# A change to a kernel

A Trainium2 kernel in Tile. Each change is traced through the code before it is run; then its result is given, and at the end why.

## The inputs

From the reference program:

~~~python
D_MODEL = 1024
BATCH = 1
SEQ = 1024
DEPTH = 1
DSA_PATTERNS = ((128, 1), (512, 4), (2048, 16))
DSA_GROUPS = 3
DSA_HEADS = 8
DSA_HEAD_DIM = 64
DSA_WIDTH = DSA_HEADS * DSA_HEAD_DIM
DSA_BLOCK = 128
ROPE_THETA = 10000.0
GDN_HEADS = 8
GDN_KEY_DIM = 64
GDN_VAL_DIM = 64
GDN_K_WIDTH = GDN_HEADS * GDN_KEY_DIM
GDN_V_WIDTH = GDN_HEADS * GDN_VAL_DIM
GDN_CONV = 4
GDN_CHUNK = 64
NORM_EPS = 1e-6
IN_SIZES = (
    DSA_GROUPS * 3 * DSA_WIDTH,
    DSA_WIDTH,
    2 * GDN_K_WIDTH + GDN_V_WIDTH,
    GDN_V_WIDTH,
    GDN_HEADS,
    GDN_HEADS,
    D_MODEL,
    D_MODEL,
)
IN_WIDTH = sum(IN_SIZES)
kernel_name = 'hybrid_dilated_attn_gated_deltanet_block'
_drawn_inputs = setup_inputs
def setup_inputs(seed: int = 0) -> dict:
    key = jax.random.key(seed)
    ks = jax.random.split(key, 12)
    f32 = jnp.float32
    x = jax.random.normal(ks[0], (BATCH, SEQ, D_MODEL), f32)
    norm_w = 1.0 + 0.05 * jax.random.normal(ks[1], (DEPTH, D_MODEL), f32)
    w_in = jax.random.normal(ks[2], (DEPTH, D_MODEL, IN_WIDTH), f32) * D_MODEL ** -0.5
    conv_w = jax.random.normal(ks[3], (DEPTH, GDN_CONV, 2 * GDN_K_WIDTH + GDN_V_WIDTH), f32) * GDN_CONV ** -0.5
    a_log = jnp.log(jax.random.uniform(ks[4], (DEPTH, GDN_HEADS), f32, 1.0, 16.0))
    dt_bias = 0.5 * jax.random.normal(ks[5], (DEPTH, GDN_HEADS), f32)
    gdn_norm_w = 1.0 + 0.05 * jax.random.normal(ks[6], (DEPTH, GDN_VAL_DIM), f32)
    w_up_a = jax.random.normal(ks[7], (DEPTH, DSA_WIDTH, D_MODEL), f32) * DSA_WIDTH ** -0.5
    w_up_b = jax.random.normal(ks[8], (DEPTH, GDN_V_WIDTH, D_MODEL), f32) * GDN_V_WIDTH ** -0.5
    w_out = jax.random.normal(ks[9], (DEPTH, D_MODEL, D_MODEL), f32) * D_MODEL ** -0.5
    final_norm_w = 1.0 + 0.05 * jax.random.normal(ks[10], (D_MODEL,), f32)
    return {'x': x, 'norm_w': norm_w, 'w_in': w_in, 'conv_w': conv_w, 'a_log': a_log,
            'dt_bias': dt_bias, 'gdn_norm_w': gdn_norm_w, 'w_up_a': w_up_a, 'w_up_b': w_up_b,
            'w_out': w_out, 'final_norm_w': final_norm_w}
def setup_inputs(seed=0):
    import zlib
    import numpy as np
    out = dict(_drawn_inputs(seed))
    spreads = {}
    factors = {'gdn_norm_w': 3.654}
    for name, (base, spread) in spreads.items():
        noise = np.random.default_rng([zlib.crc32(name.encode()), seed]).standard_normal(out[name].shape)
        drawn = base * np.exp(spread * noise) if base else spread * noise
        out[name] = jnp.asarray(drawn.astype(out[name].dtype))
    for name, factor in factors.items():
        out[name] = (out[name] * factor).astype(out[name].dtype)
    return out
~~~

## The kernel

This version passes the check below. Parts that the changes do not touch are left out, as marked.

~~~python
from contextlib import ExitStack
import numpy as np
import concourse.bass as bass
import concourse.tile as tile
from concourse import mybir
from concourse._compat import with_exitstack
F32 = mybir.dt.float32
F16 = mybir.dt.float16
BF16 = mybir.dt.bfloat16
AF = mybir.ActivationFunctionType
ALU = mybir.AluOpType
AX = mybir.AxisListType
PSUM = bass.MemoryType.PSUM
S = 1024
# ... lines 15 to 43 left out
def hybrid_block(ctx: ExitStack, tc: tile.TileContext, A):
    nc = tc.nc
    V, SC, PE, GP = nc.vector, nc.scalar, nc.tensor, nc.gpsimd
    def STT(out, in0, scalar, in1, op0, op1, eng=None):
        (eng or V).scalar_tensor_tensor(out, in0, scalar, in1, op0=op0, op1=op1)
    def TT(out, in0, in1, op, eng=None):
        (eng or V).tensor_tensor(out, in0, in1, op)
# ... lines 51 to 53 left out
    def bank(tag, bufs):
        return ps.tile([128, 512], F32, name=f"ps_{tag}", tag=tag, bufs=bufs)
    start = [ctx.enter_context(ExitStack()) for _ in range(2)]
    wst = ctx.enter_context(tc.tile_pool(name="wst", bufs=1))
    sp = start[0].enter_context(tc.tile_pool(name="start", bufs=1))
# ... lines 59 to 77 left out
    ident = part(128)
    normw = part(KT)
    later = part(128)
    upto = part(128)
# ... lines 82 to 88 left out
    gnw = part(1)
# ... lines 90 to 99 left out
    V.tensor_scalar(nw16, normw, H_SCALE, None, op0=ALU.mult)
    first = base.tile([128, 1], F32, name="first")
    SC.activation(first, epsc, AF.Sqrt)
    def load_w(src, c, n=256, eng=None):
# ... lines 104 to 112 left out
    def mm3_steps(out, w, mov, ks=range(KT), first=True, last=True):
# ... lines 114 to 116 left out
        for i, k in enumerate(ks):
            PE.matmul(out, lhsT=wh(k), rhs=mh(k), start=first and i == 0, stop=False, skip_group_check=True)
            PE.matmul(out, lhsT=wh(k), rhs=ml(k), start=False, stop=False, skip_group_check=True)
            PE.matmul(out, lhsT=wl(k), rhs=mh(k), start=False, stop=last and i == len(ks) - 1,
                      skip_group_check=True)
# ... lines 122 to 125 left out
    def proj(w, ct, hf, out):
        hi, lo = w
        p = bank("mm", 3)
        cs, ts = slice(ct * 128, ct * 128 + 128), slice(hf * 512, hf * 512 + 512)
# ... lines 130 to 136 left out
    class Feed:
# ... lines 138 to 140 left out
        def add(self, name, src, gen):
            self.units.append((name, src, gen))
        def later(self, n, fn):
# ... lines 144 to 155 left out
        def prefetch(self, i, at):
            if i < len(self.units) and i not in self.w:
                self.w[i] = unit_tiles()
                self.fetch(self.units[i][1], self.w[i], at)
        def step(self):
# ... lines 161 to 169 left out
            if self.left == 0:
                assert next(self.cur, "end") == "end"
                self.done.add(self.units[len(self.done)][0])
# ... lines 173 to 192 left out
    def add_squares(i, acc, c):
        eng = GP
        for k in (4 * c, 4 * c + 2):
            dst = acc if k == 0 else sp.tile([128, 2, 256], F32, name="sq", tag="sq", bufs=2)
            SC.activation(dst, xs[i][:, k:k + 2], AF.Square)
            if k:
                TT(acc, acc, dst, ALU.add, eng)
        if c:
            TT(acc[:, 0], acc[:, 0], acc[:, 1], ALU.add, eng)
    def new_acc(i):
        return xt[:, i, 0:512].rearrange("p (a b) -> p a b", a=2)
    def rstd(i, acc):
        pr = bank("G", 2)
        for tt in range(2):
            PE.matmul(pr[:, tt:tt + 1], lhsT=acc[:, 0, tt * 128:tt * 128 + 128], rhs=ones[:, 0:1],
                      start=(tt == 0), stop=True, skip_group_check=True)
        r = rr[:, 2 * i:2 * i + 2]
        SC.activation(r, pr[:, 0:2], AF.Sqrt, bias=epsc, scale=1.0 / D)
        V.reciprocal(r, r)
        TT(diag, ident[:, None, :].to_broadcast([128, 2, 128]), r[:, :, None].to_broadcast([128, 2, 128]), ALU.mult)
    def spread(i):
        pb = bank("G", 2)
        PE.matmul(pb[:, :256], lhsT=ones, rhs=diag.rearrange("p a b -> p (a b)"), start=True, stop=True)
        return pb
    def scale_x(i, pb, c, eng=None):
        for k in range(4 * c, 4 * c + 4):
            x = xs[i][:, k]
            STT(x, x, nw16[:, k:k + 1], pb[:, :256], ALU.mult, ALU.mult, eng)
    def split_h(i, c, n=4):
        for k in range(4 * c, 4 * c + 4, n):
            x, hl = xs[i][:, k:k + n], [h[:, k:k + n, i * 256:i * 256 + 256] for h in (h_hi, h_lo)]
            SC.copy(hl[0], x)
            TT(hl[1], x, hl[0], ALU.subtract)
    def quarter(p, w, ct, i):
        cs, ts = slice(ct * 128, ct * 128 + 128), slice(i * 256, i * 256 + 256)
        mm3(p[:, i % 2 * 256:i % 2 * 256 + 256], (lambda k: w[0][:, k, cs], lambda k: w[1][:, k, cs]),
            (lambda k: h_hi[:, k, ts], lambda k: h_lo[:, k, ts]), first=(i % 2 == 0))
    def rstd_rows(t):
        for c in range(2):
            junk = sp.tile([128, 2, 256], F32, name="sq", tag="sq", bufs=2).rearrange("p a b -> p (a b)")
            SC.activation(junk, xt[:, t, 512 * c:512 * c + 512], AF.Square, accum_out=ss[:, 2 * t + c:2 * t + c + 1])
        s0, s1 = ss[:, 2 * t:2 * t + 1], ss[:, 2 * t + 1:2 * t + 2]
        SC.activation(s0, s0, AF.Identity, bias=epsc, scale=1.0 / D)
        SC.activation(s1, s1, AF.Sqrt, bias=s0, scale=1.0 / D)
        V.reciprocal(s1, s1)
    def scale_rows(t):
        for c in range(2):
            x, n = xt[:, t, 512 * c:512 * c + 512], nwr[:, 512 * c:512 * c + 512]
            STT(x, x, ss[:, 2 * t + 1:2 * t + 2], n, ALU.mult, ALU.mult)
    def turn_rows(t):
        pts = [bank("G", 2), bank("G", 2)]
        for k in range(KT):
            PE.transpose(pts[k // 4][:, k % 4 * 128:k % 4 * 128 + 128], xt[:, t, 128 * k:128 * k + 128], ident)
        return pts
    def split_rows(t, pts, cs=(0, 1)):
        for c in cs:
# ... lines 249 to 251 left out
            STT(lo, p, H_SCALE, hi, ALU.mult, ALU.subtract)
    def rows_product(ps_, w, t, c):
        ts = slice(t * 128, t * 128 + 128)
        for a, b in ((0, h_hi), (0, h_lo), (1, h_hi)):
            for ct in range(2):
                for k in range(4 * c, 4 * c + 4):
                    PE.matmul(ps_[ct][:, ts], lhsT=w[a][:, k, ct * 128:ct * 128 + 128], rhs=b[:, k, ts],
                              start=(a == 0 and b is h_hi and t == 0 and k == 0), stop=(a == 1 and k == KT - 1),
                              skip_group_check=True)
    src = [A["w"][att_unit(2, 0, i)] for i in range(2)]
    w_first = [unit_tiles(), unit_tiles()]
    stage = [load_w(src[0], c, eng=nc.sync) for c in range(2)]
# ... lines 264 to 267 left out
    stage += [load_w(src[1], c, eng=nc.sync) for c in range(2)]
# ... lines 269 to 272 left out
    qk = [[bank("mm", 3), bank("mm", 3)], [bank("S", 2), bank("S", 2)]]
    ss = base.tile([128, 8], F32, name="ss0")
    with tc.manual_schedule(engines={nc.vector.engine, nc.scalar.engine}):
# ... lines 276 to 280 left out
        V.tensor_scalar(wq[0][:, 0:4], stage[0], W_SCALE, None, op0=ALU.mult)
# ... lines 282 to 333 left out
        V.tensor_copy(hide_b, hide64)
        V.tensor_copy(ident_b, ident)
        V.tensor_scalar(cw, convw, 0.5 * P_SCALE, None, op0=ALU.mult)
        q = [bank("mm", 3), bank("O", 1)]
        for ct in range(2):
            quarter(q[ct], wq, ct, 2)
# ... lines 340 to 343 left out
    def new_oT(br, ct, pool):
        n = 2 if ct < 2 else 3
        oT[br, ct] = pool.tile([128, S], F32, name=f"oT{br}{ct}", tag=f"oT{br}{n}", bufs=n)
    dram = {}
    for g in (1, 2):
        for hs in range(2):
            dram[g, hs] = tc.dram_tile([S, 264], F32, name=f"og{g}{hs}")
    kp_ = ctx.enter_context(ExitStack())
    kp = kp_.enter_context(tc.tile_pool(name="keys", bufs=1, side="right"))
    kT = [kp.tile([128, 16, 64], F32, name=f"kT{c}") for c in range(4)]
# ... lines 354 to 357 left out
    tabs = rp.tile([128, 2, S], F32, name="tabs")
# ... lines 359 to 362 left out
    def rope_evict(p, ct, offset=None):
        with tc.high_priority(offset=offset):
            x = rp.tile([128, 512], F32, name="rx", tag=f"rx{ct}", bufs=2)
            SC.copy(x, p)
        return x
    def rope_half(g, pt, hf, ab, offset=0):
        d = DIL[g]
        ts = slice(hf * 512, hf * 512 + 512)
        with tc.high_priority(offset=offset):
            cos, sin = tabs[:, 0, ts], tabs[:, 1, ts]
            for n, (u, v, op) in (("A", (0, 1, ALU.subtract)), ("B", (1, 0, ALU.add))):
# ... lines 374 to 379 left out
                ov = o.rearrange("p (n r) -> p r n", r=d)
                nn = 512 // d
                dst = [pt[n + x].rearrange("p (r n) -> p r n", r=d)[:, :, hf * nn:hf * nn + nn]
                       for x in "hl"]
                SC.copy(dst[0], ov)
                TT(dst[1], ov, dst[0], ALU.subtract)
    def rope_out(pt, pieces):
        with tc.high_priority():
            for name, dst in pieces:
                for hd in range(4):
                    for o in dst(hd):
                        nc.sync.dma_start(out=o, in_=pt[name][32 * hd:32 * hd + 32])
    def rope_tiles():
        return {n: rp.tile([128, S], F16, name=f"pc{n}", tag=f"pc{n}", bufs=1) for n in ("Ah", "Al", "Bh", "Bl")}
    def rope_unit(g, tiles, what):
        def gen(w):
            pt = rope_tiles()
            pieces = pieces_of(tiles(), what)
            for hf in range(2):
                ab = []
                def out(p):
                    ab.append(rope_evict(p, len(ab)))
                    if len(ab) == 2:
                        rope_half(g, pt, hf, ab)
                        if hf == 1:
                            rope_out(pt, pieces)
                for ct in range(2):
                    yield from proj(w, ct, hf, out)
        return gen
    def rope_first(g, ws, pieces):
        pts = [rope_tiles(), {}]
        for n in "AB":
            both = ap.tile([128, 2, S], F16, name=f"pk{n}", tag="Vh" if n == "A" else "Vl", bufs=2)
            pts[1][n + "h"], pts[1][n + "l"] = both[:, 0], both[:, 1]
        for pt, banks in zip(pts, qk):
            rope_half(g, pt, 0, [rope_evict(p, ct, 0) for ct, p in enumerate(banks)], 0)
        ab = [q, [bank("S", 2), bank("S", 2)]]
        for i, u in ((2, 1), (3, 0), (3, 1)):
            for ct in range(2):
                quarter(ab[u][ct], ws[u], ct, i)
        for pt, banks in zip(pts, ab):
            rope_half(g, pt, 1, [rope_evict(p, ct) for ct, p in enumerate(banks)])
        for pt, pc in zip(pts, pieces):
            rope_out(pt, pc)
    def qk_tiles():
        return (ap.tile([128, 4, S], F16, name="Qs", tag="Qs", bufs=2),
                ap.tile([128, 4, S], F16, name="Ks", tag="Ks", bufs=2),
                ap.tile([128, 4, S], F16, name="Kl", tag="Kl", bufs=2))
# ... lines 428 to 445 left out
    def v_unit(g, tiles):
        def gen(w):
# ... lines 448 to 451 left out
            for jj in range(4):
                p = bank("mm", 3)
                for u in range(2):
                    j = 2 * jj + u
                    for i, _ in enumerate(mm3_steps(
                            p[:, u * 256:u * 256 + 256], (lambda k: tok(g, h_hi, k, j), lambda k: tok(g, h_lo, k, j)),
                            (lambda k: wh[:, k], lambda k: wl[:, k]), first=(u == 0))):
                        if u == 1 and i == KT - 1:
                            with tc.high_priority():
# ... lines 461 to 463 left out
                                STT(vl, p, H_SCALE * P_SCALE, vh, ALU.mult, ALU.subtract)
# ... lines 465 to 468 left out
    def att_run(g, hs, ts, pace):
        Q, K, Kl, Vh, Vl = ts
# ... lines 471 to 477 left out
        def scores(s):
# ... lines 479 to 485 left out
            psc = bank("S", 2)
            ks = slice(kb[0] * 128, kb[0] * 128 + 128 * nk)
            qs = slice(j * 128, j * 128 + 128)
            for u in range(2):
                hd = 2 * u + par
                out = psc[:, u * 256:u * 256 + 128 * nk]
                PE.matmul(out, lhsT=Q[:, hd, qs], rhs=K[:, hd, ks], start=(u == 0), stop=False,
                          skip_group_check=True)
                PE.matmul(out, lhsT=Q[:, hd, qs], rhs=Kl[:, hd, ks], start=False, stop=True,
                          skip_group_check=True)
            P = ap.tile([128, 2, 256], F32, name="sm", tag="sm", bufs=2)
            Ps[s] = P
            for u in range(2):
                hd = 2 * u + par
                with tc.high_priority():
                    V.tensor_tensor_reduce(P[:, u, :128 * nk], psc[:, u * 256:u * 256 + 128 * nk], mask,
                                           -cexp, -NEG, ALU.add, ALU.min, accum_out=osb[:, 256 + hd:257 + hd])
# ... lines 503 to 506 left out
        def turn(s):
            nk = len(blocks(steps[s][0]))
            P = Ps.pop(s)
            pt = bank("G", 2)
            for u in range(2):
                for i in range(nk):
                    c = (u * nk + i) * 128
                    PE.transpose(pt[:, c:c + 128], P[:, u, i * 128:i * 128 + 128], ident)
            n = 256 * nk
            th = ap.tile([128, 512], F16, name="th", tag="th", bufs=2)
            tl = ap.tile([128, 512], F16, name="tl", tag="tl", bufs=2)
            with tc.high_priority():
                SC.copy(th[:, :n], pt[:, :n])
                TT(tl[:, :n], pt[:, :n], th[:, :n], ALU.subtract)
            ths[s] = th, tl
        def values(s):
# ... lines 523 to 525 left out
            th, tl = ths.pop(s)
            if par == 0:
                pos[j] = bank("O", 1)
            po = pos[j]
            for u in range(2):
                hd = 2 * u + par
                out = po[:, hd * 64:hd * 64 + 64]
                vs = slice(hd * 64, hd * 64 + 64)
                for i, b in enumerate(kb):
                    c = slice((u * nk + i) * 128, (u * nk + i) * 128 + 128)
                    PE.matmul(out, lhsT=th[:, c], rhs=Vh[:, b, vs], start=(hd == 0 and i == 0), stop=False,
                              skip_group_check=True)
                    PE.matmul(out, lhsT=th[:, c], rhs=Vl[:, b, vs], start=False, stop=False,
                              skip_group_check=True)
                    PE.matmul(out, lhsT=tl[:, c], rhs=Vh[:, b, vs], start=False, stop=(i == nk - 1),
                              skip_group_check=True)
# ... lines 542 to 544 left out
            SC.copy(osb[:, :256], po[:, :256])
            if g == 1:
                dst = dram[g, hs].rearrange("(n r) c -> r n c", r=4)[j // 2, 128 * (j % 2):128 * (j % 2) + 128]
                nc.scalar.dma_start(out=dst, in_=osb)
# ... lines 549 to 567 left out
    def combine(hs, j, osb):
        rows = slice(j * 128, j * 128 + 128)
        og = ap.tile([128, 2, 264], F32, name="og", tag="og", bufs=2)
        for i, g in enumerate((1, 2)):
            nc.sync.dma_start(out=og[:, i], in_=dram[g, hs][rows])
        md = ap.tile([128, 3, 8], F32, name="md", tag="md", bufs=2)
        V.tensor_copy(md[:, 0], osb[:, 256:264])
        V.tensor_copy(md[:, 1:3], og[:, :, 256:264])
# ... lines 576 to 580 left out
        TT(sml, md[:, :, :4], mx[:, 0:1].to_broadcast([128, 3, 4]), ALU.subtract)
        SC.activation(f, sml, AF.Exp, scale=-1.0)
        TT(sml, f, md[:, :, 4:8], ALU.mult)
        TT(mx[:, 1], sml[:, 0], sml[:, 1], ALU.add)
        TT(mx[:, 1], mx[:, 1], sml[:, 2], ALU.add)
        V.reciprocal(mx[:, 2], mx[:, 1])
        STT(f, f, 1.0 / H_SCALE, mx[:, 2:3].to_broadcast([128, 3, 4]), ALU.mult, ALU.mult)
        def hv(x):
            return x.rearrange("p (h v) -> p h v", v=64)
        for i, src in ((1, og[:, 0, :256]), (2, og[:, 1, :256]), (0, osb[:, :256])):
            TT(hv(src), hv(src), f[:, i, :, None].to_broadcast([128, 4, 64]), ALU.mult)
        acc = ap.tile([128, 256], F32, name="acc", tag="acc", bufs=2)
        TT(acc, og[:, 0, :256], og[:, 1, :256], ALU.add)
        TT(acc, acc, osb[:, :256], ALU.add)
        def turn_out():
            pt = bank("G", 2)
            for c in range(2):
                PE.transpose(pt[:, c * 128:c * 128 + 128], acc[:, c * 128:c * 128 + 128], ident)
            for c in range(2):
                SC.copy(oT["a", 2 * hs + c][:, rows], pt[:, c * 128:c * 128 + 128])
# ... lines 601 to 605 left out
    STT(wbas[:, :, 16:32], wba, W_SCALE, wbas[:, :, 0:16], ALU.mult, ALU.subtract)
# ... lines 607 to 609 left out
    def gate_unit(i, out):
        br, u = ("a", i) if i < 4 else ("b", i - 4)
        def gen(w):
            for c in range(2):
                for hf in range(2):
                    def take(p):
                        with tc.high_priority():
                            out(br, 2 * u + c, hf, p)
                    yield from proj(w, c, hf, take)
        feed.add(("gate", i), A["w"][U_GATE + i], gen)
    def gate_spill(br, dt, hf, p):
        if hf == 0:
            gsp[br, dt] = tc.dram_tile([128, S], F32, name=f"gsp{br}{dt}")
        t = gpool[0].tile([128, 512], F32, name="gst", tag=gpool[1], bufs=2)
        SC.activation(t, p, AF.Tanh, scale=0.5 * P_SCALE)
        nc.sync.dma_start(out=gsp[br, dt][:, hf * 512:hf * 512 + 512], in_=t)
    def gate_keep(pool, tag, bufs):
        def f(br, dt, hf, p):
            if hf == 0:
                sig[br, dt] = pool().tile([128, S], F32, name=f"sg{br}{dt}", tag=tag, bufs=bufs)
            SC.activation(sig[br, dt][:, hf * 512:hf * 512 + 512], p, AF.Tanh, scale=0.5 * P_SCALE)
        return f
    sets = [(g, hs) for g in (2, 1, 0) for hs in range(2)]
    tiles = {}
# ... lines 634 to 639 left out
    for s in sets:
        src = [A["w"][att_unit(*s, i)] for i in range(3)]
        if s != sets[0]:
            feed.add(("q",) + s, src[0], rope_unit(s[0], tiles_of(s), 0))
            feed.add(("k",) + s, src[1], rope_unit(s[0], tiles_of(s), 1))
        feed.add(("v",) + s, src[2], v_unit(s[0], tiles_of(s)))
# ... lines 646 to 661 left out
    pctx = ctx.enter_context(ExitStack())
    pp_ = pctx.enter_context(tc.tile_pool(name="gpre", bufs=1))
    gpool[:] = pp_, "gst"
    def conv_unit(hb, what, dst_of, then=None):
        def gen(w):
            for c in range(2):
                cidx = 4 * what + 2 * hb + c
                dst = dst_of(c)
                last = []
                for hf in range(2):
                    def take(p):
                        with tc.high_priority():
                            xc = pp_.tile([128, 515], F32, name="xc", tag="xc", bufs=2)
                            if hf == 0:
                                V.memset(xc[:, 0:3], 0.0)
                            else:
                                V.tensor_copy(xc[:, 0:3], last[0][:, 512:515])
                            SC.copy(xc[:, 3:515], p)
                            a = pp_.tile([128, 512], F32, name="ca", tag="ca", bufs=2)
                            SC.activation(a, p, AF.Copy, scale=cw[:, cidx, 3:4])
                            for j in (2, 1, 0):
# ... lines 683 to 695 stand in the diff
        conv_unit(hb, 1, lambda c, hb=hb: kT[2 * hb + c])
    ba = pp_.tile([128, 8, 16], F32, name="ba")
    pba = bank("mm", 3)
    for t in range(8):
        tk = slice(t * 128, t * 128 + 128)
        for k in range(KT):
            PE.matmul(pba[:, t * 32:t * 32 + 32], lhsT=h_hi[:, k, tk], rhs=wbas[:, k], start=(t == 0 and k == 0),
                      stop=False, skip_group_check=True)
            PE.matmul(pba[:, t * 32:t * 32 + 16], lhsT=h_lo[:, k, tk], rhs=wbas[:, k, 0:16], start=False,
                      stop=(k == KT - 1), skip_group_check=True)
        feed.tick(1)
# ... lines 707 to 714 stand in the diff
    V.reciprocal(beta, beta)
    TT(gg, ba[:, :, 8:16], dtb[:, None, :].to_broadcast([128, 8, 8]), ALU.add)
    STT(tmpa, gg, -1.0, gg, ALU.mult, ALU.max)
    SC.activation(tmpa, tmpa, AF.Exp, scale=-1.0)
    SC.activation(tmpa, tmpa, AF.Ln, bias=onec)
    STT(gg, gg, 0.0, tmpa, ALU.max, ALU.add)
    ea = pp_.tile([128, 8], F32, name="ea")
# ... lines 722 to 734 stand in the diff
    ones64 = pp_.tile([128, 64], F32, name="ones64")
    V.memset(ones64, 1.0)
# ... lines 737 to 744 stand in the diff
    feed.run(att_run(*sets[-1], tiles[sets[-1]], ATT_PACE_LAST))
    att.close()
    gctx = ctx.enter_context(ExitStack())
    gp = gctx.enter_context(tc.tile_pool(name="gdn", bufs=1, side="right"))
    p2_ = pctx.enter_context(tc.tile_pool(name="gpre2", bufs=1))
    def bc(x, n):
        return x[..., None].to_broadcast(list(x.shape) + [n])
    qT = [gp.tile([128, 16, 64], F32, name=f"qT{c}") for c in range(4)]
    E = [gp.tile([128, 8, 2, 2, 64], F32, name=f"E{hb}") for hb in range(2)]
    MT = [gp.tile([128, 8, 2, 2, 64], F32, name=f"MT{hb}") for hb in range(2)]
    Sb = gp.tile([128, 4, 128], F32, name="Sb")
    GP.memset(Sb, 0.0)
    Rv = gp.tile([128, 8, 8, 64], F32, name="Rv")
    kss = gp.tile([128, 8, 4], F32, name="kss")
    rk = gp.tile([128, 8, 8], F32, name="rk")
# ... lines 760 to 765 stand in the diff
        if post != 1.0:
            V.tensor_scalar(dst, dst, post, None, op0=ALU.mult)
    def heads_h2(x):
        return x.rearrange("p t (q e) -> p t e q", e=2)
    def decay(hb):
        gh = heads_h2(gg[:, :, 4 * hb:4 * hb + 4])
        for t in range(8):
            gm = p2_.tile([128, 2, 2, 64], F32, name="gm", tag="gm", bufs=2)
            TT(gm, bc(gh[:, t], 64), upto64[:, None, None, :].to_broadcast([128, 2, 2, 64]), ALU.mult)
            if t == 0:
                feed.tick(2)
            p = bank("G", 2)
            PE.matmul(p[:, :256], lhsT=later, rhs=gm.rearrange("p a b c -> p (a b c)"), start=True, stop=False)
            PE.matmul(p[:, :256], lhsT=ident_b, rhs=hide_b[:, None, :].to_broadcast([128, 4, 64]),
                      start=False, stop=True)
            SC.activation(E[hb][:, t].rearrange("p a b c -> p (a b c)"), p[:, :256], AF.Exp)
            feed.tick(2)
    kd_d = tc.dram_tile([8, 128, 8, 64], F32, name="kd_d")
    kds = []
    def spill_keys(hb, t0, p):
        hs = slice(4 * hb, 4 * hb + 4)
# ... lines 787 to 789 left out
        with tc.high_priority():
            TT(kd, p.rearrange("p (t h c) -> p t h c", t=2, c=64), bc(eGl[:, t0:t0 + 2, hs], 64), ALU.mult)
        nc.sync.dma_start(out=kd_d[t0:t0 + 2, :, hs].rearrange("t p h c -> p t h c"), in_=kd)
    def sumsq(hb, src, dst, take=None):
        for t0 in range(0, 8, 2):
            p = bank("S", 2)
            for t in (0, 1):
                for c in range(2):
                    o = (2 * t + c) * 128
                    PE.transpose(p[:, o:o + 128],
                                 src[2 * hb + c][:, 2 * (t0 + t):2 * (t0 + t) + 2].rearrange("p c i -> p (c i)"), ident)
            if take:
                take(hb, t0, p)
            with tc.high_priority():
                SC.activation(p, p, AF.Square)
                V.tensor_reduce(dst[:, t0:t0 + 2], p.rearrange("p (t h c) -> p t h c", t=2, c=64), AX.X, ALU.add)
            feed.tick(2)
    def pairs(hb, src, dst):
        for t0 in (0, 4):
            for h2 in range(2):
                p = bank("G", 2)
                rows = slice(64 * h2, 64 * h2 + 64)
                for tt in range(4):
                    for c in range(2):
                        for c2 in range(2):
                            ch = 2 * (t0 + tt) + c2
                            o = (tt * 2 + c) * 64
                            PE.matmul(p[64 * c2:64 * c2 + 64, o:o + 64], lhsT=kT[2 * hb + c][rows, ch],
                                      rhs=src[2 * hb + c][rows, ch], start=(tt == 0 and c == 0), stop=True,
                                      skip_group_check=True)
                fl = lambda x: x[:, t0:t0 + 4, h2].rearrange("p t q i -> p t (q i)")
                with tc.high_priority():
                    TT(fl(dst), p.rearrange("p (t m) -> p t m", t=4), fl(E[hb]), ALU.mult)
                feed.tick(2)
    def keys_side(hb):
        hsl = slice(4 * hb, 4 * hb + 4)
        sumsq(hb, kT, kss, spill_keys)
# ... lines 827 to 832 stand in the diff
        pairs(hb, kT, MT[hb])
        m_d = tc.dram_tile([4, 32, 32, 32], F32, name=f"m_d{hb}")
        for kb in range(4):
            b = kb % 2
            nc.sync.dma_start(out=m_d[kb].rearrange("n j i -> j n i"),
                              in_=MT[hb][32 * kb:32 * kb + 32].rearrange("p t e q i -> p (t e q) i")[:, :, 32 * b:32 * b + 32])
        feed.tick(4)
        pp = bank("G", 2)
        PE.transpose(pp[0:64, 0:128], pack.rearrange("p a t h -> p (a t h)"), ident)
        packT = p2_.tile([64, 128], F32, name="packT", tag="packT", bufs=1)
        SC.copy(packT, pp[0:64, 0:128])
        sc_d = tc.dram_tile([2, 4, 32, 32], F32, name=f"sc_d{hb}")
        for i in range(2):
            nc.sync.dma_start(out=sc_d[i].rearrange("k n i -> n k i"),
                              in_=packT[32 * i:32 * i + 32].rearrange("p (k i) -> p k i", i=32))
        bsc = p2_.tile([128, 2, 32], F32, name="bsc", tag="bsc", bufs=2)
        nc.sync.dma_start(out=bsc, in_=sc_d.rearrange("a k n i -> (k n) a i"))
        return m_d, bsc
    def solve(hb, m_d, bsc):
        As = p2_.tile([128, 32, 32], F32, name="As", tag="As", bufs=1)
        nc.sync.dma_start(out=As.rearrange("p j i -> p (j i)"), in_=m_d.rearrange("k n j i -> (k n) (j i)"))
# ... lines 854 to 856 left out
        GP.memset(X, 0.0)
        GP.memset(X.rearrange("p a b -> p (a b)")[:, ::33], 1.0)
        for k in range(31):
            n = 31 - k
            tmp = p2_.tile([128, 256], F32, name="stmp", tag="stmp", bufs=1)
            tv = tmp[:, :(k + 1) * n].rearrange("p (a b) -> p a b", b=n)
            TT(tv, As[:, k:k + 1, k + 1:].to_broadcast([128, k + 1, n]),
               X[:, :k + 1, k:k + 1].to_broadcast([128, k + 1, n]), ALU.mult)
            TT(X[:, :k + 1, k + 1:], X[:, :k + 1, k + 1:], tv, ALU.subtract)
        T1 = p2_.tile([128, 32, 32], F32, name="T1", tag="As", bufs=1)
        STT(T1, X.rearrange("p j i -> p i j"), -1.0, bsc[:, 1, :, None].to_broadcast([128, 32, 32]),
# ... lines 868 to 873 left out
    def merge(hb, u_d, t_d):
        U = MT[hb]
        T1p = p2_.tile([128, 8, 4, 32], F32, name="T1p", tag="T1p", bufs=1)
        for kb in range(4):
# ... lines 878 to 881 left out
            nc.sync.dma_start(out=U[32 * kb:32 * kb + 32].rearrange("p t e q i -> p (t e q) i")[:, :, 32 * b:32 * b + 32],
                              in_=u_d[kb].rearrange("n j i -> j n i"))
        def left(t):
            py = bank("S", 2)
            for h in range(4):
                for c2 in range(2):
                    r = 64 * c2
                    PE.matmul(py[r + 32:r + 64, h * 32:h * 32 + 32],
                              lhsT=U[r:r + 32, t, h // 2, h % 2, 32:64], rhs=T1p[r:r + 32, t, h],
                              start=(h == 0), stop=True, skip_group_check=True)
            Y = p2_.tile([128, 4, 32], F32, name="Y", tag="Y", bufs=MERGE_LAG + 1)
            bh = brk[:, t, 4 * hb:4 * hb + 4].rearrange("p (q e) -> p e q", e=2)
            for c2 in range(2):
                r = slice(64 * c2 + 32, 64 * c2 + 64)
                with tc.high_priority():
                    TT(Y[r].rearrange("p (e q) i -> p e q i", e=2),
                   py[r, :128].rearrange("p (e q i) -> p e q i", e=2, q=2), bc(bh[r], 32), ALU.mult)
            return Y
        def right(t, Y):
            pu = bank("O", 1)
            for h in range(4):
                for c2 in range(2):
                    r = 64 * c2
                    PE.matmul(pu[r:r + 32, h * 32:h * 32 + 32], lhsT=Y[r + 32:r + 64, h],
                              rhs=U[r + 32:r + 64, t, h // 2, h % 2, 32:64],
                              start=(h == 0), stop=True, skip_group_check=True)
            for c2 in range(2):
                r = slice(64 * c2, 64 * c2 + 32)
                with tc.high_priority():
                    SC.copy(U[r, t, :, :, 32:64], pu[r, :128].rearrange("p (e q i) -> p e q i", e=2, q=2))
# ... lines 912 to 919 left out
    def values(hb):
        def then(c, vT):
            h0 = 4 * hb + 2 * c
            def turn(t0):
                p = bank("O", 1)
                for tt in range(4):
                    PE.transpose(p[:, tt * 128:tt * 128 + 128],
                                 vT[:, 2 * (t0 + tt):2 * (t0 + tt) + 2].rearrange("p c i -> p (c i)"), ident)
                with tc.high_priority():
                    TT(Rv[:, t0:t0 + 4, h0:h0 + 2], p.rearrange("p (t h v) -> p t h v", t=4, v=64),
                       bc(beta[:, t0:t0 + 4, h0:h0 + 2], 64), ALU.mult)
            feed.later(V_LAG, lambda: turn(0))
            feed.later(V_LAG + 3, lambda: turn(4))
        conv_unit(hb, 2, lambda c: p2_.tile([128, 16, 64], F32, name="vT", tag="vT", bufs=2), then)
    for hb in range(2):
        values(hb)
        gate_unit(3 + hb, gate_spill)
    for hb in range(2):
        conv_unit(hb, 0, lambda c, hb=hb: qT[2 * hb + c])
    gate_unit(5, gate_spill)
    side, solved = [], []
    for hb in range(2):
        decay(hb)
    for hb in range(2):
# ... lines 944 to 951 left out
    for hb in range(2):
# ... lines 953 to 957 left out
        pairs(hb, qT, E[hb])
        sumsq(hb, qT, rq[:, :, 4 * hb:4 * hb + 4])
    feed.until(("gate", 5))
    assert not feed.late
    at, U = E, MT
    pctx.close()
    cctx = ctx.enter_context(ExitStack())
    cp = cctx.enter_context(tc.tile_pool(name="chain", bufs=1, side="right"))
    fp = ctx.enter_context(tc.tile_pool(name="fin", bufs=1))
    fpb = ctx.enter_context(tc.tile_pool(name="finb", bufs=1))
    osp = {}
    zs = {}
    def z_unit(br, u, take):
        def gen(w):
            for c in range(2):
                for hf in range(2):
                    def out(p):
                        take(br, 2 * u + c, hf, p)
                    yield from proj(w, c, hf, out)
        feed.add(("z", br, u), A["w"][U_Z + 2 * (br == "b") + u], gen)
    def z_silu(out, p):
        with tc.high_priority():
            th = fp.tile([128, 512], F32, name="zt", tag="zt", bufs=1)
            SC.activation(th, p, AF.Tanh, scale=0.5 * P_SCALE)
            STT(out, th, 1.0, p, ALU.add, ALU.mult)
    def z_now(br, ct, hf, p):
        ts = slice(hf * 512, hf * 512 + 512)
        gate = fp.tile([128, 512], F32, name="zs", tag="zs", bufs=2)
        z_silu(gate, p)
        STT(gate, gate, 0.5 * P_SCALE * H_SCALE, oT[br, ct][:, ts], ALU.mult, ALU.mult)
        if hf == 0:
            pool, n = (o2, 2) if ct in (1, 2) else (o3, 3)
            osp[br, ct] = pool.tile([128, 2, S], F16, name=f"os{br}{ct}", tag=f"oT{br}{n}", bufs=n)
        n = osp[br, ct]
        SC.copy(n[:, 0, ts], gate)
        TT(n[:, 1, ts], gate, n[:, 0, ts], ALU.subtract)
    def z_keep(br, ct, hf, p):
        if hf == 0:
            zs[ct] = fpb.tile([128, S], F32, name=f"zb{ct}", tag="oTb", bufs=5)
        z_silu(zs[ct][:, hf * 512:hf * 512 + 512], p)
    for u in range(2):
        z_unit("a", u, z_now)
    for u in range(2):
        z_unit("b", u, z_keep)
    gpool[:] = fp, "gst"
# ... lines 1003 to 1048 stand in the diff
                    TT(Sb[e, :, e], Sb[e, :, e], pS[e, :256].rearrange("p (c v) -> p c v", v=64), ALU.add)
# ... lines 1050 to 1068 stand in the diff
    for hf in range(2):
# ... lines 1070 to 1078 stand in the diff
            sc = 0.5 * P_SCALE * H_SCALE
            SC.activation(n[:, 0, ts], zs[ct][:, ts], AF.Copy, scale=sc)
            STT(n[:, 1, ts], zs[ct][:, ts], sc, n[:, 0, ts], ALU.mult, ALU.subtract)
            feed.tick(2)
    feed.until(("gate", 6))
    cctx.close()
    gctx.close()
    kp_.close()
    fp2 = ctx.enter_context(tc.tile_pool(name="fin2", bufs=1))
    NR = 10
    gate_unit(7, gate_keep(lambda: fp2, "sgk", 2))
    for br, dt in sorted(gsp, key=lambda x: x[::-1]):
        sig[br, dt] = fp2.tile([128, S], F32, name=f"sg{br}{dt}", tag="sg2", bufs=NR)
        nc.sync.dma_start(out=sig[br, dt], in_=gsp[br, dt])
    m_hi = base.tile([128, KT, S], F16, name="m_hi", tag="h_hi")
    m_lo = base.tile([128, KT, S], F16, name="m_lo", tag="h_lo")
    wo_hi = fp2.tile([128, KT, D], F16, name="wo_hi")
    wo_lo = fp2.tile([128, KT, D], F16, name="wo_lo")
    def up_unit(u):
        def gen(w):
            wh, wl = w
            for c in range(2):
                dt = 2 * u + c
                cs = slice(c * 128, c * 128 + 128)
                if u < 2:
                    uu = 2 * u + c
                    us = slice(uu * 256, uu * 256 + 256)
                    feed.fetch(A["w_out"][uu], [wo_hi[:, :, us], wo_lo[:, :, us]], (10, 13))
                for hf in range(2):
                    ts = slice(hf * 512, hf * 512 + 512)
                    for bi, br in enumerate("ab"):
                        p = bank("S", 2) if bi == 0 else bank("mm", 3)
                        for i, _ in enumerate(mm3_steps(
                                p, (lambda k: wh[:, k, cs], lambda k: wl[:, k, cs]),
                                (lambda k: osp[br, k - 4 * bi][:, 0, ts], lambda k: osp[br, k - 4 * bi][:, 1, ts]),
                                ks=range(4 * bi, 4 * bi + 4))):
                            if i == 3:
                                STT(sig[br, dt][:, ts], sig[br, dt][:, ts], 1.0, p, ALU.add, ALU.mult)
                            if i == 3 and bi:
                                m = sig["a", dt][:, ts]
                                TT(m, m, sig["b", dt][:, ts], ALU.add)
                                sc = 0.5 * P_SCALE * H_SCALE
                                SC.activation(m_hi[:, dt, ts], m, AF.Copy, scale=sc)
                                STT(m_lo[:, dt, ts], m, sc, m_hi[:, dt, ts], ALU.mult, ALU.subtract)
                            yield
        feed.add(("up", u), A["w_up"][u], gen)
# ... lines 1125 to 1129 left out
    for t in range(8):
        tk = slice(t * 128, t * 128 + 128)
# ... lines 1132 to 1137 left out
        for c, (c0, c1) in enumerate(zip(edges, edges[1:])):
            cs = slice(c0, c1)
            p = bank("mm", 3)[:, :c1 - c0]
            mm3(p, (lambda k: m_hi[:, k, tk], lambda k: m_lo[:, k, tk]),
                (lambda k: wo_hi[:, k, cs], lambda k: wo_lo[:, k, cs]))
            STT(xr[:, cs], p, P_SCALE, xr[:, cs], ALU.mult, ALU.add)
            SC.activation(junk[:, :c1 - c0], xr[:, cs], AF.Square, accum_out=ss[:, min(c, 1):min(c, 1) + 1])
            if c:
                TT(ss[:, 0:1], ss[:, 0:1], ss[:, 1:2], ALU.add)
# ... lines 1147 to 1150 left out
        V.reciprocal(r, ss[:, 2:3])
        if t < 7:
            STT(xr, xr, r, fw, ALU.mult, ALU.mult)
            nc.sync.dma_start(out=A["out"][tk], in_=xr)
        else:
            V.tensor_scalar(y[:, :640], y[:, :640], r, None, op0=ALU.mult)
# ... lines 1157 to 1159 left out
def _constants():
    f = np.float32
    p = np.arange(128)
    same = (p[:, None] // 64) == (p[None, :] // 64)
# ... lines 1164 to 1174 left out
    ang = (np.arange(S, dtype=f)[:, None] * inv[None, :]).astype(f).astype(np.float64)
# ... lines 1176 to 1195 left out
    for hb in range(2):
# ... lines 1197 to 1202 left out
def _layout(x, norm_w, w_in, conv_w, a_log, dt_bias, gdn_norm_w, w_up_a, w_up_b, w_out, final_norm_w):
# ... lines 1204 to 1206 left out
    rows = lambda v: np.broadcast_to(np.asarray(v).reshape(1, -1), (128, np.asarray(v).size))
    cons = np.concatenate([
# ... lines 1209 to 1212 left out
        rows(np.asarray(a_log)[0]),
        rows(np.asarray(dt_bias)[0]),
# ... lines 1215 to 1220 left out
    return {
# ... lines 1222 to 1224 left out
        "nwr": c(rows(norm_w)),
# ... lines 1226 to 1231 left out
        "fnw": c(rows(final_norm_w)),
    }
def kernel(**inputs):
# ... lines 1235 to 1240 left out
    aps["out"] = nc.dram_tensor("out_0", (S, D), F32, kind="ExternalOutput").ap()
# ... lines 1242 to 1244 left out
    return r.results[0]["out_0"].reshape(1, S, D)
~~~

## The check

Each version is built for the chip and then run in the instruction-level simulator with its race detector on. The run must end, and the outputs must be finite and agree with the reference within bounds. A version can fail by a data race, a semaphore race, a deadlock, NaN or inf, wrong values, a read of memory that it has not written, or a refusal by the build. The simulator fills memory that was never written with NaN and refuses most reads of bytes that still belong to an earlier tile. Tile gives a tile its slot at its first write; tiles of one tag take their slots in the order in which the code first writes them, while other ready work may be reordered; a deadlock over slots is found when the kernel is built.

## Change 1, to the kernel above

~~~diff
--- before.py
+++ after.py
@@ -683,13 +683,24 @@
                                 STT(a, xc[:, j:j + 512], cw[:, cidx, j:j + 1], a, ALU.mult, ALU.add)
                             th = pp_.tile([128, 512], F32, name="cth", tag="cth", bufs=1)
                             SC.activation(th, a, AF.Tanh)
-                            STT(dst[:, 8 * hf:8 * hf + 8].rearrange("p c i -> p (c i)"), th, 1.0, a,
-                                ALU.add, ALU.mult)
+                            if hb == 0:
+                                STT(dst[:, 8 * hf:8 * hf + 8].rearrange("p c i -> p (c i)"), th, 1.0, a,
+                                    ALU.add, ALU.mult)
+                            else:
+                                dv = dst[:, 8 * hf:8 * hf + 8].rearrange("p (t c) i -> p t c i", c=2)
+                                tv, av = [x.rearrange("p (t c i) -> p t c i", c=2, i=64) for x in (th, a)]
+                                for b in range(2):
+                                    STT(dv[:, :, b], tv[:, :, 1 - b], 1.0, av[:, :, 1 - b], ALU.add, ALU.mult)
                         last.append(xc)
                         if hf == 1 and then:
                             then(c, dst)
                     yield from proj(w, c, hf, take)
         feed.add(("gdn", hb, what), A["w"][gdn_unit(hb, what)], gen)
+    def by_chunk(dst, x, hbs=(0, 1)):
+        for hb in hbs:
+            for b in range(2):
+                r = slice(64 * b, 64 * b + 64)
+                V.tensor_copy(dst[r, :, b ^ hb], x[r, :, 4 * hb:4 * hb + 4])
     gate_unit(1, gate_spill)
     gate_unit(2, gate_spill)
     for hb in range(2):
@@ -707,8 +718,8 @@
     pv = pba[:, :256].rearrange("p (t c) -> p t c", c=32)
     SC.activation(ba, pv[:, :, 16:32], AF.Copy, scale=P_SCALE)
     STT(ba, pv[:, :, 0:16], P_SCALE, ba, ALU.mult, ALU.add)
-    beta = kp.tile([128, 8, 8], F32, name="beta")
-    gg = kp.tile([128, 8, 8], F32, name="gg")
+    bg = kp.tile([128, 2, 8, 8], F32, name="bg")
+    beta, gg = bg[:, 0], bg[:, 1]
     tmpa = pp_.tile([128, 8, 8], F32, name="tmpa")
     SC.activation(beta, ba[:, :, 0:8], AF.Exp, scale=-1.0)
     V.tensor_scalar(beta, beta, 1.0, None, op0=ALU.add)
@@ -722,13 +733,11 @@
     SC.activation(ea, alog, AF.Exp)
     STT(gg, gg, -1.0, ea[:, None, :].to_broadcast([128, 8, 8]), ALU.mult, ALU.mult)
     eG = kp.tile([128, 8, 8], F32, name="eG")
+    eGs = kp.tile([128, 8, 2, 4], F32, name="eGs")
     eGl = kp.tile([128, 8, 8], F32, name="eGl")
     dec = kp.tile([128, 8, 2, 4], F32, name="dec")
     feed.tick(5)
     pg = bank("G", 2)
-    ggf = gg.rearrange("p t h -> p (t h)")
-    PE.matmul(pg[:, 0:64], lhsT=upto, rhs=ggf, start=True, stop=True, skip_group_check=True)
-    PE.matmul(pg[:, 64:128], lhsT=later, rhs=ggf, start=False, stop=True, skip_group_check=True)
     gx = pp_.tile([128, 8, 2, 8], F32, name="gx")
     for c2 in range(2):
         V.tensor_scalar(gx[:, :, c2], gg, half_ind[:, c2:c2 + 1], None, op0=ALU.mult)
@@ -737,8 +746,17 @@
     for h2 in range(2):
         PE.matmul(pg[64 * h2:64 * h2 + 64, 128:192], lhsT=ones64,
                   rhs=gx.rearrange("p t c (q e) -> p (t c) q e", e=2)[:, :, :, h2],
+                  start=True, stop=True, skip_group_check=True)
+    hi4 = bg[:, :, :, 4:8]
+    for b in range(2):
+        PE.matmul(pg[64 * b:64 * b + 64, 192:256], lhsT=ident[:, 64 - 64 * b:128 - 64 * b], rhs=hi4,
                   start=False, stop=True, skip_group_check=True)
+    SC.copy(hi4, pg[:, 192:256].rearrange("p (a t h) -> p a t h", a=2, t=8))
+    ggf = gg.rearrange("p t h -> p (t h)")
+    PE.matmul(pg[:, 0:64], lhsT=upto, rhs=ggf, start=False, stop=True, skip_group_check=True)
+    PE.matmul(pg[:, 64:128], lhsT=later, rhs=ggf, start=False, stop=True, skip_group_check=True)
     SC.activation(eG.rearrange("p t h -> p (t h)"), pg[:, 0:64], AF.Exp)
+    by_chunk(eGs, eG)
     SC.activation(eGl.rearrange("p t h -> p (t h)"), pg[:, 64:128], AF.Exp)
     SC.activation(dec.rearrange("p t c q -> p (t c q)"), pg[:, 128:192], AF.Exp)
     feed.tick(ATT_LEAD)
@@ -760,6 +778,9 @@
     rq = gp.tile([128, 8, 8], F32, name="rq")
     brk = gp.tile([128, 8, 8], F32, name="brk")
     bgk = gp.tile([128, 8, 8], F32, name="bgk")
+    rks = gp.tile([128, 8, 2, 4], F32, name="rks")
+    rqs = gp.tile([128, 8, 2, 4], F32, name="rqs")
+    bgks = gp.tile([128, 8, 2, 4], F32, name="bgks")
     def rnorm(dst, ssum, post):
         SC.activation(ssum, ssum, AF.Sqrt, bias=epsc)
         V.reciprocal(dst, ssum)
@@ -827,6 +848,8 @@
         rnorm(rk[:, :, hsl], kss, 1.0)
         TT(brk[:, :, hsl], rk[:, :, hsl], beta[:, :, hsl], ALU.mult)
         TT(bgk[:, :, hsl], brk[:, :, hsl], eG[:, :, hsl], ALU.mult)
+        by_chunk(bgks, bgk, (hb,))
+        by_chunk(rks, rk, (hb,))
         pack = p2_.tile([128, 2, 8, 4], F32, name="pack", tag="pack", bufs=1)
         for i, x in enumerate((brk, rk)):
             V.tensor_copy(pack[:, i].rearrange("p t (e q) -> p t e q", e=2), heads_h2(x[:, :, hsl]))
@@ -1003,46 +1026,56 @@
     gate_unit(6, gate_spill)
     oss = gp.tile([128, 8, 8], F32, name="oss")
     ob = Rv
-    def pv(x):
+    def hv(x):
         return x.rearrange("p (h v) -> p h v", v=64)
+    def rows(b):
+        return slice(64 * b, 64 * b + 64)
+    order = [(hb, j) for j in range(4) for hb in range(2)]
     for t in range(8):
         if t == 1:
             rnorm(rq, rq, 0.125)
+            by_chunk(rqs, rq)
         kdec = cp.tile([128, 8, 64], F32, name="kdec", tag="kdec", bufs=2)
         nc.sync.dma_start(out=kdec, in_=kd_d[t])
-        oq = cp.tile([128, 8, 64], F32, name="oq", tag="oq", bufs=1)
-        vn = cp.tile([128, 8, 64], F32, name="vn", tag="vn", bufs=2)
+        oq = cp.tile([128, 2, 4, 64], F32, name="oq", tag="oq", bufs=1)
+        vn = cp.tile([128, 2, 4, 64], F32, name="vn", tag="vn", bufs=2)
         for c2 in range(2):
             ch = 2 * t + c2
-            r = slice(64 * c2, 64 * c2 + 64)
-            z = Rv[:, 0]
+            z = cp.tile([128, 4, 64], F32, name="z", tag="z", bufs=1)
             if ch:
-                z = cp.tile([128, 8, 64], F32, name="z", tag="z", bufs=1)
-                pk, pq = [bank("S", 2), bank("S", 2)]
-                for p, src in ((pk, kT), (pq, qT)):
-                    for c in range(4):
-                        PE.matmul(p[r, c * 128:c * 128 + 128], lhsT=src[c][:, ch], rhs=Sb[:, c],
-                                  start=(c == 0), stop=True, skip_group_check=True)
+                pkq = bank("S", 2)
+                for i, src in enumerate((kT, qT)):
+                    for c in (0, 2, 1, 3):
+                        hb, o = c // 2, i * 256 + c % 2 * 128
+                        b = c2 ^ hb
+                        PE.matmul(pkq[rows(b), o:o + 128], lhsT=src[c][:, 2 * t + b], rhs=Sb[:, c],
+                                  start=(i == 0 and c % 2 == 0), stop=True, skip_group_check=True)
                 with tc.high_priority():
-                    TT(z[r], pv(pk[r]), bc(bgk[r, t], 64), ALU.mult)
-                    TT(z[r], Rv[r, t], z[r], ALU.subtract)
-                TT(oq[r], pv(pq[r]), bc(eG[r, t], 64), ALU.mult)
+                    TT(z, hv(pkq[:, :256]), bc(bgks[:, t, c2], 64), ALU.mult)
+                    for hb in range(2):
+                        r = rows(c2 ^ hb)
+                        TT(z[r], Rv[r, t, 4 * hb:4 * hb + 4], z[r], ALU.subtract)
+                TT(oq[:, c2], hv(pkq[:, 256:]), bc(eGs[:, t, c2], 64), ALU.mult)
                 TT(Sb, Sb, bc(dec[:, t, c2], 128), ALU.mult)
             else:
-                GP.memset(oq[r], 0.0)
+                GP.memset(oq[:, 0], 0.0)
+                for hb in range(2):
+                    SC.copy(z[rows(hb)], Rv[rows(hb), 0, 4 * hb:4 * hb + 4])
             feed.tick(PACE[0])
             pvn = bank("O", 1)
-            for h in range(8):
-                PE.matmul(pvn[r, h * 64:h * 64 + 64], lhsT=U[h // 4][r, t, h % 2, (h % 4) // 2], rhs=z[r, h],
-                          start=(h == 0), stop=True, skip_group_check=True)
+            for n, (hb, j) in enumerate(order):
+                r = rows(c2 ^ hb)
+                PE.matmul(pvn[r, j * 64:j * 64 + 64], lhsT=U[hb][r, t, j % 2, j // 2], rhs=z[r, j],
+                          start=(n < 2), stop=True, skip_group_check=True)
             with tc.high_priority():
-                TT(vn[r], pv(pvn[r]), bc(rk[r, t], 64), ALU.mult)
+                TT(vn[:, c2], hv(pvn[:, :256]), bc(rks[:, t, c2], 64), ALU.mult)
             feed.tick(PACE[1])
             pS = bank("G", 2)
-            for h in range(8):
-                e = slice(64 * (h % 2), 64 * (h % 2) + 64)
-                PE.matmul(pS[e, h // 2 * 64:h // 2 * 64 + 64], lhsT=kdec[r, h], rhs=vn[r, h],
-                          start=(h < 2), stop=True, skip_group_check=True)
+            for q in range(2):
+                for n, (hb, e) in enumerate(((0, 0), (1, 1), (1, 0), (0, 1))):
+                    r, c = rows(c2 ^ hb), 2 * hb + q
+                    PE.matmul(pS[rows(e), c * 64:c * 64 + 64], lhsT=kdec[r, 2 * c + e], rhs=vn[r, c2, 2 * q + e],
+                              start=(q == 0 and n < 2), stop=True, skip_group_check=True)
             with tc.high_priority():
                 for h2 in range(2):
                     e = slice(64 * h2, 64 * h2 + 64)
@@ -1050,19 +1083,21 @@
             feed.tick(PACE[2])
         po = bank("G", 2)
         for c2 in range(2):
-            r = slice(64 * c2, 64 * c2 + 64)
-            for h in range(8):
-                PE.matmul(po[r, h * 64:h * 64 + 64], lhsT=at[h // 4][r, t, h % 2, (h % 4) // 2], rhs=vn[r, h],
-                          start=(h == 0), stop=True, skip_group_check=True)
-        TT(ob[:, t], oq, pv(po), ALU.add)
-        SC.activation(oq, ob[:, t], AF.Square)
+            for n, (hb, j) in enumerate(order):
+                r, o = rows(c2 ^ hb), (4 * c2 + j) * 64
+                PE.matmul(po[r, o:o + 64], lhsT=at[hb][r, t, j % 2, j // 2], rhs=vn[r, c2, j],
+                          start=(c2 == 0 and n < 2), stop=True, skip_group_check=True)
+        oq, obt = oq.rearrange("p c h v -> p (c h) v"), ob[:, t]
+        TT(obt, oq, hv(po), ALU.add)
+        SC.activation(oq, obt, AF.Square)
         V.tensor_reduce(oss[:, t], oq, AX.X, ALU.add)
     fac = gp.tile([128, 8, 8], F32, name="fac")
-    TT(fac, rq, rq, ALU.mult)
+    rqf = rqs.rearrange("p t c h -> p t (c h)")
+    TT(fac, rqf, rqf, ALU.mult)
     STT(fac, fac, 1.0 / 64.0, oss, ALU.mult, ALU.mult)
     SC.activation(fac, fac, AF.Sqrt, bias=epsc)
     V.reciprocal(fac, fac)
-    TT(fac, fac, rq, ALU.mult)
+    TT(fac, fac, rqf, ALU.mult)
     for t in range(8):
         TT(ob[:, t], ob[:, t], bc(fac[:, t], 64), ALU.mult)
     feed.tick(OB_LAG)
@@ -1070,9 +1105,12 @@
         for ct in range(4):
             ts = slice(hf * 512, hf * 512 + 512)
             p = bank("G", 2)
+            hb, h0 = ct // 2, ct % 2 * 2
             for t in range(4):
-                PE.transpose(p[:, t * 128:t * 128 + 128],
-                             ob[:, 4 * hf + t, 2 * ct:2 * ct + 2].rearrange("p h v -> p (h v)"), ident)
+                for c2 in range(2):
+                    r, o = rows(c2 ^ hb), (2 * t + c2) * 64
+                    PE.transpose(p[:, o:o + 64], ob[r, 4 * hf + t, 4 * c2 + h0:4 * c2 + h0 + 2].rearrange("p h v -> p (h v)"),
+                                 ident[r, r])
             STT(zs[ct][:, ts], p, gnw, zs[ct][:, ts], ALU.mult, ALU.mult)
             n = osp["b", ct] if ("b", ct) in osp else fpb.tile([128, 2, S], F16, name=f"osb{ct}", tag="oTb", bufs=5)
             osp["b", ct] = n
~~~

### Trace

1. The hunks, in order.
- `conv_unit`: for `hb` = 1 the two 64-token chunks of each pair swap places in `kT`, `qT`, `vT`. New helper `by_chunk`.
- `beta`, `gg` become views of one tile `bg` [128,2,8,8].
- New `eGs`. The `upto`/`later` matmuls into `pg` (tag G) move down.
- `pg[.., 128:192]` gets `start=True`. Two `ident` matmuls into `pg[.., 192:256]` and an `SC.copy` swap the partition halves of `hi4`. `by_chunk(eGs, eG)`.
- New `rks`, `rqs`, `bgks`, of which two are filled in `keys_side`.
- Chain: `oq`, `vn` [128,2,4,64], `z` [128,4,64]. One bank `pkq` (S) replaces `pk`, `pq`. `pvn` (O) and `pS` (G) use both row halves.
- `po` (G) is re-indexed, and `fac` uses `rqs`.
- The final transposes split into 64-row pieces into one bank `p` (G).

2. The swap in `conv_unit`. `dv[:, :, b]` takes `tv[:, :, 1 - b]`, so for `hb` = 1 chunk 2t+c2 lies at position 2t+(c2^1). Both b are written, so `dst` is full. `xc` stays in token order, and `xc[:, 0:3]` from `last[0][:, 512:515]` still carries the right history. The operands are three-dimensional and start at partition 0, all on VectorE.

3. Do the flags in `pg` lose a sum? The Trainium skill, "PSUM — Partial Sum Buffer", states that a first matmul clears the written-bits of the whole bank on the quadrants it writes, and that a later matmul without the flag overwrites where the bit is clear.
- h2 = 0 clears quadrants 0 and 1. h2 = 1 clears quadrants 2 and 3. Columns 128:192 are written.
- The `start=False` matmuls hit 192:256, 0:64 and 64:128, each untouched since the clear, so each overwrites.
- All of them read partitions 0:128, one row tile.

4. Is the gate swap consistent? For b = 0, `lhsT=ident[:, 64:128]` puts source partition 64+m at output m. For b = 1, `ident[:, 0:64]` puts m at 64+m. The free size 2·8·4 = 64 matches 192:256. `gx` reads `gg` before `SC.copy(hi4, ...)` overwrites it, a write-after-read on tile `bg` that Tile orders, so `dec[:, t, c2]` keeps true chunk indices. `eG` and `eGl` come from the swapped `ggf` and match the swapped rows of `Rv` and `kd`. The definitions of `upto` and `later` are left out; only `same` (blocks of 64) is printed.

5. Who writes the `by_chunk` tiles first? `dst[r(b), :, b ^ hb]` covers, for hb = 0, (rows 0:64, c 0) and (64:128, c 1). For hb = 1 it covers (0:64, c 1) and (64:128, c 0). All four blocks are written once both `hb` have run.
- `bgks` and `rks` are filled per `keys_side(hb)`; its calls are left out.
- `rqs` is filled at t = 1, after `rnorm`, and read only in `fac` after the loop.
- At chunk c2, rows b hold head group c2^b, as the chain expects.

6. `pkq`, at ch = 1 (t = 0, c2 = 1).
- i = 0: c = 0 gives b = 1, rows 64:128, columns 0:128, start. c = 2 gives b = 0, rows 0:64, columns 0:128, start. c = 1 and c = 3 write 128:256.
- i = 1 writes 256:512 onto clear bits.
- `src[2][:, 0]` is true chunk 1 by step 2. At ch = 15, c = 2 reads position 14.
- Each half gets one start, and `lhsT` spans 128 partitions throughout.
- At ch = 0 the two `SC.copy` lines fill `z[0:64]` and `z[64:128]`, and `GP.memset(oq[:, 0], 0.0)` fills an SBUF tile. Both inputs of `TT(z[r], Rv[r, ...], z[r])` start in the same quadrant.

7. `pvn` and `po`. `order` begins (0,0), (1,0), so `n < 2` starts each half once. Operands and output share `r`: row tile 0 writes only quadrants 0 and 1, and row tile 64 writes only quadrants 2 and 3. In `po`, c2 = 1 moves to columns 256:512 under the same pairing. No quadrant is reached from two row tiles. The same PSUM page also quotes a stricter vendor rule by bank alone, so this is a possible fault and no more.

8. `pS`: do two row tiles write one bank and quadrant? At ch = 0, q = 0:
- n = 0: `kdec[0:64, 0]`, out `pS[0:64, 0:64]`, start.
- n = 1: `kdec[64:128, 5]`, out `pS[64:128, 128:192]`, start.
- n = 2: `kdec[64:128, 4]`, out `pS[0:64, 128:192]`.
- n = 3: `kdec[0:64, 1]`, out `pS[64:128, 0:64]`.
Head indices agree (2c+e = 4hb+2q+e), and the columns are disjoint per half. Quadrants 0 and 1 of this single bank are written by row tile 0 (n = 0) and row tile 64 (n = 2). Quadrants 2 and 3 are written by row tile 64 (n = 1) and row tile 0 (n = 3). Across the q boundary, q = 1 repeats the mix at columns 64:128 and 192:256. Before the change all eight matmuls of a `pS` bank used one `r`.

9. Does anything order these writes? They touch disjoint bytes, and no instruction of another engine stands between them. `vn[:, c2]` is written by one `TT`, so all eight become ready together. Tile gives two TensorE instructions queue order only. The Trainium skill, "TensorE: Matmul & The Clock Gate", states that matmuls start and end in program order, yet those in different row groups overlap, starting about 4 ns apart. The matmul n = 1 between n = 0 and n = 2 therefore does not drain n = 0. The PSUM page states that two TensorE writes from different row tiles of one tiling mode into one bank and quadrant collide, with an error from 4 fp32 columns upward. These write 64 columns. This is a PSUM bank conflict, present in all 16 chunks, ch = 15 included.

10. The final transposes. For ct = 0, t = 0: c2 = 0 reads `ob[0:64, ...]` with `ident[0:64, 0:64]` into `p[:, 0:64]`, and c2 = 1 reads `ob[64:128, ...]` into `p[:, 64:128]`. The indices are right: column group 4·c2+h0 on rows c2^hb is head 4hb+h0, and o restores token order. Both write all four quadrants of one bank, back to back, from different row tiles. That is the same conflict, met after the chain.

11. Space and slots. The new small tiles add 4 × 256 B per partition, and `z` halves from 2048 B to 1024 B. Tag S takes one bank per chunk instead of two. `z` has one slot, and its last readers, the `pvn` matmuls, need nothing from the next chunk, so the slot is released in time.

12. Weighing. The layout, the start flags and the first writes close in steps 2 to 7, so wrong values or unwritten reads are not expected ahead of the chain. The first certain fault is the unordered pair of row tiles in `pS` at ch = 0, built into the instruction stream on every schedule. The transposes of step 10 follow later, and the bank-only reading of `pvn` is merely possible. The forecast is a data race reported as a PSUM bank conflict between TensorE writes.

Verdict before the run: it fails with a data race (chance of passing: 14 in 100).

### Result

The version failed with a data race.

~~~text
PsumBankConflict: PSUM bank conflict (core 0): PE WRITE(ps_G_10497) and the earlier PE WRITE(ps_G_10497) both use PSUM bank 5, partitions 0-31, and nothing orders them: the earlier instruction is PE instruction #11443 and engine PE is only synchronized with PE instructions through #11430. PSUM collision: two Tensor Engine matmuls from different row tiles (stationary operands at SBUF partitions 0 and 64, tiling mode 64x64) write the same PSUM bank quadrant (partitions 0-63 and 0-63) without ordering. The PE array runs different row tiles of one tiling mode concurrently; on trn2 this is NRT error 1004 (PSUM_COLLISION) at 4 or more fp32 columns per matmul and silently wrong sums at 1-2 columns.
Prior Instruction I-10498 :  PE Matmult wait:S[DVE_49]>=1251 out=[dt.float32@ps_G_10497_set:[[512, 64], [1, 64]]] in=[dt.float32@vn_10447_set:[[512, 64], [1, 64]], dt.float32@kdec_10444_set:[[512, 64], [1, 64]]] start_tensor_calc=True stop_tensor_calc=True tile_size=(64, 64) tile_position=(0, 0) 
Current Instruction I-10500 :  PE Matmult out=[dt.float32@ps_G_10497_set+128:[[512, 64], [1, 64]]] in=[dt.float32@vn_10447_set+32768:[[512, 64], [1, 64]], dt.float32@kdec_10444_set+33024:[[512, 64], [1, 64]]] start_tensor_calc=False stop_tensor_calc=True tile_size=(64, 64) tile_position=(64, 0) 
~~~

## Trying a fix

Step 8 found it. I-10498 is n = 0, `kdec[0:64, 0]`; I-10500 is n = 2, since +33024 = 64·512 + 256 names `kdec[64:128, 4]`. Both write partitions 0-63 of `ps_G_10497`, bank 5. Step 10 names the same slip in the final transposes.

~~~diff
--- before.py
+++ after.py
@@ -1071,14 +1071,16 @@
                 TT(vn[:, c2], hv(pvn[:, :256]), bc(rks[:, t, c2], 64), ALU.mult)
             feed.tick(PACE[1])
-            pS = bank("G", 2)
+            pS = [bank("G", 2), bank("S", 2)]
             for q in range(2):
                 for n, (hb, e) in enumerate(((0, 0), (1, 1), (1, 0), (0, 1))):
                     r, c = rows(c2 ^ hb), 2 * hb + q
-                    PE.matmul(pS[rows(e), c * 64:c * 64 + 64], lhsT=kdec[r, 2 * c + e], rhs=vn[r, c2, 2 * q + e],
-                              start=(q == 0 and n < 2), stop=True, skip_group_check=True)
+                    PE.matmul(pS[hb][rows(e), q * 64:q * 64 + 64], lhsT=kdec[r, 2 * c + e], rhs=vn[r, c2, 2 * q + e],
+                              start=(q == 0), stop=True, skip_group_check=True)
             with tc.high_priority():
                 for h2 in range(2):
                     e = slice(64 * h2, 64 * h2 + 64)
-                    TT(Sb[e, :, e], Sb[e, :, e], pS[e, :256].rearrange("p (c v) -> p c v", v=64), ALU.add)
+                    for hb in range(2):
+                        cs = slice(2 * hb, 2 * hb + 2)
+                        TT(Sb[e, cs, e], Sb[e, cs, e], pS[hb][e, :128].rearrange("p (c v) -> p c v", v=64), ALU.add)
             feed.tick(PACE[2])
         po = bank("G", 2)
@@ -1110,6 +1112,7 @@
                 for c2 in range(2):
                     r, o = rows(c2 ^ hb), (2 * t + c2) * 64
-                    PE.transpose(p[:, o:o + 64], ob[r, 4 * hf + t, 4 * c2 + h0:4 * c2 + h0 + 2].rearrange("p h v -> p (h v)"),
-                                 ident[r, r])
+                    PE.matmul(p[:, o:o + 64],
+                              lhsT=ob[:, 4 * hf + t, 4 * c2 + h0:4 * c2 + h0 + 2].rearrange("p h v -> p (h v)"),
+                              rhs=ident[:, r], start=(t == 0 and c2 == 0), stop=True, skip_group_check=True)
             STT(zs[ct][:, ts], p, gnw, zs[ct][:, ts], ALU.mult, ALU.mult)
             n = osp["b", ct] if ("b", ct) in osp else fpb.tile([128, 2, S], F16, name=f"osb{ct}", tag="oTb", bufs=5)
~~~

Within a chunk each `pS` bank now belongs to one `hb`, hence one row tile, and its q = 0 matmuls start both halves. The final products read all 128 partitions, and `ident[:, r]` selects the wanted rows. The second bank comes from tag S, where `pkq` takes one of two slots, so the total stays eight. Remaining risks are a later hidden fault, slot order, and rounding where a transpose became a matmul; all look small. Chance of passing: 85 in 100.

The patched version passed the check.

The run confirms that the reported pair is gone and that the values agree; the patched version was not run on a chip. The patch cures the fault: each `pS` bank of a chunk serves one row tile, so the two row tiles may still run at once, in different banks. The update of `Sb` becomes four adds, and tag S gives up its spare slot. The final 64-row transposes, not tested alone, become 128-row matmuls, which gives up their row tiling.

## Why change 1 failed

The rule is in the message and in the Trainium skill, "PSUM — Partial Sum Buffer": unordered TensorE writes from different row tiles of one tiling mode into one bank and quadrant collide, with error 1004 from 4 fp32 columns. These write 64 columns, so a chip would be harmed too (not run). In the original kernel all eight matmuls of a `pS` bank shared one `r`, and each final transpose read all 128 partitions.

The trace in hindsight. Steps 8 and 9 decided it, and both hold.

Step 10's second fault was not reached by the failing run. The patched version removes it together with the first, so no run shows it alone. Step 7's doubt on `pvn` and `po` is settled for the checker only: the patched version keeps both pairings and passes. The vendor's stricter rule by bank alone leaves the chip open there (not run). Steps 4 and 5 rested on left-out lines: the definitions of `upto` and `later`, and the calls of `keys_side`. The pass bears out their use in the swapped layout.

To carry over. When a change makes neighbouring matmuls or transposes take their operands from different row tiles, such as the two partition halves, list for each PSUM bank and quadrant the start partitions of the operands that write it. Two different row tiles of one tiling mode with no wait between them can collide, even on disjoint columns.
